# Transformer layer with window attention, retention, product-key experts and a gated projection

A Trainium2 kernel in raw Bass, and a series of changes to it. Each change is traced through the code, then its result is given.

The kernel runs one transformer layer over 576 tokens held feature-major, 512 of a prompt and 64 of eight short sequences. Weight blocks stream in by DMA, and each is split into a float32r high part by the scalar engine and a low part by the vector or GpSimd engine; the tensor engine adds three products per slice into two-slot rings of PSUM banks, `ring_a` and `ring_b`. Four norms sum squares on the tensor engine; in the first three the vector and scalar engines write the normalised slices as `h_hi` and `h_lo` through the small ring `hf`. Counting semaphores order everything: `s_raw`, `s_hi`, `s_lo` and `s_used` follow the weight blocks, `s_free_a` and `s_free_b` the ring read-outs, `h_done` the normalised slices. `Chain` orders the vector engine's own dependent instructions by counting them and waiting for the count.

## The inputs

The reference program's inputs, by name, type and shape:

~~~text
x_prompt: float32 [1, 512, 2048]
x_sample: float32 [8, 8, 2048]
cache_k_win: float32 [1, 8, 128, 4, 64]
cache_v_win: float32 [1, 8, 128, 4, 64]
state_ret: float32 [1, 8, 8, 64, 128]
p_prompt: float32 [1, 1, 512, 256]
p_sample: float32 [1, 8, 8, 256]
ln1: float32 [1, 2048]
w_in: float32 [1, 2048, 8704]
attn_sinks: float32 [1, 16]
ln_ret: float32 [1, 1024]
w_branch_attn: float32 [1, 1024, 2048]
w_branch_ret: float32 [1, 1024, 2048]
w_out: float32 [1, 2048, 2048]
ln2: float32 [1, 2048]
w_peer_query: float32 [1, 2048, 2048]
peer_sub_keys: float32 [1, 2, 128, 128]
peer_u: float32 [1, 16384, 2048]
peer_v: float32 [1, 16384, 2048]
ln_ple: float32 [1, 2048]
w_ple_gate: float32 [1, 2048, 2048]
w_ple_proj: float32 [1, 256, 2048]
ln_final: float32 [2048]
~~~

## The kernel

This version passes the check below. Parts that the changes do not touch are left out, as marked.

~~~python
from contextlib import ExitStack, contextmanager
import numpy as np
import concourse.bass as bass
from concourse import mybir
F32 = mybir.dt.float32
F32R = mybir.dt.float32r
U32 = mybir.dt.uint32
ALU = mybir.AluOpType
ACT = mybir.ActivationFunctionType
AX = mybir.AxisListType
P = 128
D = 2048
KD = D // P
NP_TOK, NB_S, NS_S = 512, 8, 8
T = NP_TOK + NB_S * NS_S
TH = T // 2
TT = 5
ROWS = [P] * 4 + [T - 4 * P]
HA, KVA, DA = 16, 4, 64
HR, DKR, DVR = 8, 64, 128
PH, NK, TOPK = 8, 128, 16
PAST = 2048
EPS = 1e-6
QA, KA, VA, QR, KR, VR = 0, 8, 10, 12, 16, 20
N_FEAT = 28
GR, GA, GB = 0, 8, 24
N_SPILL = 40
B_IN = 0
B_BR = B_IN + (N_FEAT + N_SPILL) * 2
B_O = B_BR + KD * 2
B_Q = B_O + KD * 2
B_U = B_Q + KD * 2
NCHUNK = NK
GRP = 4
NG = NCHUNK // GRP
GT = 48
NGT = T // GT
NPRE = 8
PRE = NPRE * GRP
PRE_A, PRE_B = PRE - NGT - 6, PRE - 6
B_V = B_U + PRE * 2
B_UV = B_V + (NPRE - 1) * 8
B_PG = B_U + 2 * NCHUNK * 2
N_BLOCKS = B_PG + 36
A_IN, A_BR = 0, N_FEAT
A_O = A_BR + 2 * KD
A_Q = A_O + KD
A_V = A_Q + KD
A_PG = A_V + NG * KD
R_IN, R_U = 0, N_SPILL
R_PG = R_U + NCHUNK
SCALE = DA ** -0.5
class Chain:
    def __init__(self, eng, sem):
        self.eng, self.sem, self.n, self.loops = eng, sem, 0, []
    def did(self, ins):
        ins.then_inc(self.sem, 1)
        self.n += 1
    def wait(self, back=0):
        v = self.n - back
        for reg, per in self.loops:
            v = reg * per + v
        self.eng.wait_ge(self.sem, v)
    @contextmanager
    def loop(self, count, per):
        with self.eng.Fori(0, count) as i:
            start = self.n
            self.loops.append((i, per))
            yield i
            self.loops.pop()
            assert self.n - start == per, (self.n - start, per)
        self.n = start + per * count
def at_step(base, loops, scale=1):
    v = base
    for reg, per in loops:
        v = reg * (per * scale) + v
    return v
def halves(ap):
    return ap.rearrange("p (a b) -> p a b", a=2)
def build(nc, d, o):
    ctx = ExitStack()
    with ctx:
        base = (nc.sbuf_base + 63) // 64 * 64
        limit = base + nc.sbuf_bytes_remaining - 64
        def at(name, shape, dt, offset):
            size = 4
            for s in shape[1:]:
                size *= s
            assert offset % 4 == 0 and base + offset + size <= limit, (name, offset, size, limit - base)
            return nc.alloc_sbuf_tensor_at(name, shape, dt, offset=base + offset)
        def run(start, *items):
            out = []
            for name, shape, dt in items:
                out.append(at(name, shape, dt, start))
                size = 4
                for s in shape[1:]:
                    size *= s
                start += (size + 31) // 32 * 32
            return out, start
        TB = T * 4
# ... lines 101 to 107 left out
        gsp = at("gsp", [P, 2, T], F32, e - 2 * TB)
        rA = e
        rX = rA
        rM = rA + KD * TB
        rH = rA + 38 * TB
        rZ = rH + 32 * TB
        x = at("x", [P, KD, T], F32, rX)
        h_hi = at("h_hi", [P, KD, T], F32R, rH)
        h_lo = at("h_lo", [P, KD, T], F32R, rH + KD * TB)
        (sq, hf), _ = run(rZ, ("sq", [P, 2, T], F32), ("hf", [P, 4, T], F32))
        feat = at("feat", [P, N_FEAT, T], F32, rA)
        (cos_t, sin_t, spill), e = run(rA + N_FEAT * TB, ("cos_t", [P, T], F32), ("sin_t", [P, T], F32),
                                       ("spill", [P, 2, T], F32))
        (pT, att, s_prompt, qx, rot_c, rot_s, qs), _ = run(
            rA + (N_FEAT + 2) * TB, ("pT", [P, 2, 4, P], F32), ("att", [P, 2, 2, P], F32),
            ("s_prompt", [P, 4, P], F32), ("qx", [P, 2, P], F32), ("rot_c", [P, T], F32), ("rot_s", [P, T], F32), ("qs", [P, NB_S, 2, 4 * NS_S], F32))
        (v_tok, k_tok, vr_tok, o_a, o_r), _ = run(
            rH, ("v_tok", [P, TT, 256], F32), ("k_tok", [P, TT, HR, DKR], F32), ("vr_tok", [P, TT, HR, DVR], F32),
            ("o_a", [P, 8, T], F32), ("o_r", [P, HR, T], F32))
        (ck, cv, mask_p, mask_c, mask_n, cross, kdec, mkd, sm, mx, sums, esink, den), _ = run(
            rZ, ("ck", [P, 2, 2, P], F32), ("cv", [P, 2, 256], F32), ("mask_p", [P, 256], F32),
            ("mask_c", [P, P], F32), ("mask_n", [P, NB_S, 64], F32), ("cross", [P, 4, 192], F32),
            ("kdec", [P, HR], F32), ("mkd", [P, HR, NB_S], F32), ("sm", [P, 2, 2, 256], F32),
            ("mx", [P, 2, 4], F32), ("sums", [P, 2, 2], F32), ("esink", [P, 2, 2], F32), ("den", [P, 2, 4], F32))
        (s0, intra, intra_s, kb), _ = run(
            rA + VR * TB, ("s0", [P, 2, NB_S, P], F32), ("intra", [P, HR, P], F32),
            ("intra_s", [P, HR, 64], F32), ("kb", [P, 2, NB_S, DKR], F32))
        (gn_d, gn_sq, gn_g, gn_ms, gn_rs), _ = run(
            rZ, ("gn_d", [P, 2, T], F32), ("gn_sq", [P, T], F32), ("gn_g", [P, 2, T], F32), ("gn_ms", [P, T], F32),
            ("gn_rs", [P, T], F32))
# ... lines 138 to 158 left out
        PS = ctx.enter_context(nc.psum_tensor("PS", [P, 8, 512], F32))
        def ring_a(t):
            return PS[:, 2 * (t % 2):2 * (t % 2) + 2, 0:TH]
        def ring_b(t):
            return PS[:, 4 + 2 * (t % 2):6 + 2 * (t % 2), 0:TH]
        names = """raw0 raw1 hi lo used free_a free_b vt const tab x0 x1 x2 x3 x_again kv0 kv1 s0a s0b gn0 gn1 gab0 gab1 gin0 gin1
# ... lines 165 to 170 left out
        S = {n: ctx.enter_context(nc.semaphore("s_" + n)) for n in names}
# ... lines 172 to 175 left out
        def _(sp):
            def loads(b0, b1):
                with sp.Fori(0, (b1 - b0) // 2) as i:
                    for u in range(2):
                        sp.wait_ge(s_lo, i * 2 + (b0 + u - 1))
                        sp.dma_start(raw[:, u].rearrange("p m c -> p (m c)"), d["w"][i * 2 + (b0 + u)]
                                     ).then_inc(s_raw[u], 16)
# ... lines 183 to 185 left out
            for n in range(KD // 2):
                sp.wait_ge(S["h_done"], 3 * KD + 2 * n + 2)
                sp.dma_start(o["y"][:, 2 * n:2 * n + 2], x[:, 2 * n:2 * n + 2]).then_inc(S["out"], 16)
            sp.wait_ge(S["out"], 16 * (KD // 2))
# ... lines 190 to 198 left out
        def _(pool):
# ... lines 200 to 260 left out
            def split(b, loops=()):
                pool.wait_ge(s_hi, at_step(b + 1, loops))
                nc.gpsimd.tensor_tensor(wlo[:, b % 2], raw[:, b % 2], whi[:, b % 2].bitcast(F32), ALU.subtract
                                        ).then_inc(s_lo, 1)
            def put(t, loops=()):
                bl, tl = [(r, 4) for r in loops], [(r, 2) for r in loops]
                split(B_U + 2 * t + 2, bl)
                split(B_U + 2 * t + 3, bl)
                pool.wait_ge(s_free_b, at_step(N_SPILL + t + 1, tl))
                pool.dma_start(d["asp"][at_step(t, tl)], gsp[:, t % 2]).then_inc(S[f"asp{t % 2}"], 16)
# ... lines 271 to 282 left out
            for u in range(2):
                pool.wait_ge(S[f"gput{u}"], 16 * (NGT // 2))
                pool.wait_ge(S[f"asp{u}"], 16 * (PRE // 2))
            def gates(q, u):
                pool.dma_start(g_in[:, u], d["g_scr"][:, :, bass.ds(q * 2, 2)].rearrange("b j i t -> j b i t")
                               ).then_inc(S[f"gin{u}"], 16)
            def acts(t, u):
                pool.wait_ge(S["gl"], t + 1)
                pool.dma_start(gl[:, u], d["asp"][t]).then_inc(S[f"gl{u}"], 16)
# ... lines 292 to 301 left out
            gates(PRE // 2, 0)
            pool.wait_ge(S["gl"], PRE + 2)
            gates(PRE // 2 + 1, 1)
            with pool.Fori(PRE // 4 + 1, NCHUNK // 4) as i:
                for u in range(2):
                    pool.wait_ge(S["gl"], i * 4 + 2 * u)
                    gates(i * 2 + u, u)
            pool.wait_ge(s_used, B_PG)
            pool.dma_start(p_raw[:], d["pT"]).then_inc(S["p"], 16)
        @block.scalar
        def _(act):
            def split(b, loops=()):
                act.wait_ge(s_raw[b % 2], at_step(16 * (b // 2 + 1), loops, 8))
                if b >= 2:
                    act.wait_ge(s_used, at_step(b - 1, loops))
                nc.scalar.activation(whi[:, b % 2], raw[:, b % 2], ACT.Copy).then_inc(s_hi, 1)
            def norm(r):
                with act.Fori(0, KD // 2) as i:
                    for u in range(2):
                        act.wait_ge(S["sqm"], i * 2 + (KD * r + u + 1))
                        nc.scalar.activation(sq[:, u], x[:, i * 2 + u], ACT.Square).then_inc(S["sq"], 1)
                roots(r)
            def roots(r):
                act.wait_ge(S["ms"], r + 1)
                nc.scalar.activation(rstd[:], rms_m[:], ACT.Sqrt).then_inc(S["rt"], 1)
                if r < 3:
                    with act.Fori(0, KD // 4) as i:
                        for u in range(4):
                            act.wait_ge(S["hf"], i * 4 + (KD * r + u + 1))
                            nc.scalar.activation(h_hi[:, i * 4 + u], hf[:, u], ACT.Copy).then_inc(S["hhi"], 1)
            split(0)
            split(1)
            for k in range(KD):
                if k % 4 == 0:
                    act.wait_ge(S[f"x{k // 4}"], 16)
                act.wait_ge(S["sqm"], k + 1)
                nc.scalar.activation(sq[:, k % 2], x[:, k], ACT.Square).then_inc(S["sq"], 1)
            roots(0)
            with act.Fori(0, N_FEAT) as i:
                split(2, [(i, 2)])
                split(3, [(i, 2)])
            def spilled(n, t0, func):
                def one(t, loops=()):
                    b = 2 * (N_FEAT + t)
                    split(b + 2, [(r, 4) for r in loops])
                    split(b + 3, [(r, 4) for r in loops])
                    if t >= 2:
                        act.wait_ge(S[f"spill{t % 2}"], at_step(16 * (t // 2), [(r, 1) for r in loops], 16))
                    nc.scalar.activation(halves(spill[:, t % 2]), ring_b(t), func).then_inc(s_free_b, 1)
                one(t0)
                one(t0 + 1)
# ... lines 353 to 357 left out
            act.wait_ge(S["const"], 160)
            nc.scalar.activation(nsink_q[:], sink_q[:], ACT.Copy, scale=-1.0).then_inc(S["as_e"], 1)
            nc.scalar.activation(nsink_r[:], sink_r[:], ACT.Copy, scale=-1.0).then_inc(S["as_e"], 1)
            for tt in range(TT):
                n = ROWS[tt]
                act.wait_ge(S["tr_v"], tt + 1)
                nc.scalar.activation(vr_tok[0:n, tt].rearrange("p (a h) v -> p a (h v)", a=2), PS[0:n, 6:8, :],
                                     ACT.Copy).then_inc(S["trf_v"], 1)
            def exps(n):
                act.wait_ge(S["as_m"], n + 1)
                w = 128 if n % 4 == 0 else 256
                for u in range(2):
                    nc.scalar.activation(sm[:, n % 2, u, 0:w], sm[:, n % 2, u, 0:w], ACT.Exp,
                                         bias=mx[:, n % 2, 2 + u:3 + u],
                                         accum_out=sums[:, n % 2, u:u + 1]).then_inc(S["as_e"], 1)
                    nc.scalar.activation(esink[:, n % 2, u:u + 1], sink_q[:, n // 4, u:u + 1], ACT.Exp,
                                         bias=mx[:, n % 2, 2 + u:3 + u]).then_inc(S["as_e"], 1)
            def copy_pt(n):
                act.wait_ge(S["as_t"], n + 1)
                if n >= 2:
                    act.wait_ge(S["as_o"], n - 1)
                k = 2 if n % 4 == 0 else 4
                nc.scalar.activation(pT[:, n % 2, 0:k], PS[:, 4 + n % 2, 0:128 * k].rearrange(
                    "p (a b) -> p a b", b=P), ACT.Copy).then_inc(S["as_tc"], 1)
            for u in range(2):
                act.wait_ge(S[f"spill{u}"], 16 * (N_SPILL // 2))
            for n in range(32 + 1):
                if n < 32:
# ... lines 386 to 388 left out
            def exps_s(b):
                act.wait_ge(S["bs_m"], b + 1)
                nc.scalar.activation(sm[:, b % 2, 0, 0:192], sm[:, b % 2, 0, 0:192], ACT.Exp,
                                     bias=mx[:, b % 2, 1:2], accum_out=sums[:, b % 2, 0:1]).then_inc(S["bs_e"], 1)
                nc.scalar.activation(esink[:, b % 2, 0:1], sink_r[:], ACT.Exp,
                                     bias=mx[:, b % 2, 1:2]).then_inc(S["bs_e"], 1)
# ... lines 395 to 427 left out
            def weights(b0, n, loops=()):
                with act.Fori(0, n) as j:
                    split(b0, [*loops, (j, 2)])
                    split(b0 + 1, [*loops, (j, 2)])
# ... lines 432 to 435 left out
            def gelu_out(t, loops=()):
                if t >= 2:
                    act.wait_ge(S[f"asp{t % 2}"], at_step(16 * (t // 2), loops, 16))
                nc.scalar.activation(halves(gsp[:, t % 2]), ring_b(t), ACT.Gelu).then_inc(s_free_b, 1)
            def plain(t, loops=()):
                bl = [(r, 4) for r in loops]
                split(B_U + 2 * t + 2, bl)
                split(B_U + 2 * t + 3, bl)
                gelu_out(t, [(r, 1) for r in loops])
# ... lines 445 to 476 left out
            weights(B_V + 2, 4 * (NPRE - 1))
            def chunks(b0, t0, loops=()):
                with act.Fori(0, GRP // 2) as j:
                    for u in range(2):
                        bl = [*[(r, 16 * n) for r, n in loops], (j, 4)]
                        tl = [*[(r, GRP * n) for r, n in loops], (j, 2)]
                        split(b0 + 2 * u + 2, bl)
                        split(b0 + 2 * u + 3, bl)
                        act.wait_ge(S["gl"], at_step(t0 + u + 1, tl))
                        nc.scalar.activation(halves(gl[:, u]), ring_b(u), ACT.Gelu).then_inc(s_free_b, 1)
            with act.Fori(0, (NG - NPRE) // 2) as i:
                for g in range(2):
# ... lines 489 to 491 left out
            weights(B_PG + 2, 2)
            act.wait_ge(s_free_a, A_PG)
            norm(2)
            with act.Fori(0, KD // 2 - 1) as i:
                for u in range(2):
                    split(B_PG + 6 + 2 * u, [(i, 4)])
                    split(B_PG + 7 + 2 * u, [(i, 4)])
                    act.wait_ge(S["pas"], i * 2 + (u + 1))
                    nc.scalar.activation(halves(sg[:, u]), ring_b(u), ACT.Sigmoid).then_inc(s_free_b, 1)
            for n in (KD - 2, KD - 1):
                if n == KD - 2:
                    split(N_BLOCKS - 2)
                    split(N_BLOCKS - 1)
                act.wait_ge(s_used, B_PG + 4 + 2 * n + 2)
                act.wait_ge(S["pas"], n + 1)
                nc.scalar.activation(halves(sg[:, n % 2]), ring_b(n), ACT.Sigmoid).then_inc(s_free_b, 1)
            act.wait_ge(S["pas"], KD + 2)
            norm(3)
        @block.vector
        def _(dve):
            ch = Chain(dve, S["chain"])
            v = nc.vector
            def split(b, loops=()):
                dve.wait_ge(s_hi, at_step(b + 1, loops))
                v.tensor_tensor(wlo[:, b % 2], raw[:, b % 2], whi[:, b % 2].bitcast(F32), ALU.subtract
                                ).then_inc(s_lo, 1)
            def hi_lo(src, hi, lo):
                ch.did(v.tensor_copy(hi, src))
                ch.wait()
                return v.tensor_tensor(lo, src, hi.bitcast(F32), ALU.subtract)
            def inverse_root(rstd=rstd, rms_m=rms_m):
                ch.did(v.reciprocal(rstd[:], rstd[:]))
                ch.wait()
                ch.did(v.tensor_tensor(rms_m[:], rms_m[:], rstd[:], ALU.mult))
                ch.wait()
                ch.did(v.tensor_tensor(rms_m[:], rms_m[:], rstd[:], ALU.mult))
                ch.wait()
                ch.did(v.tensor_scalar(rms_m[:], rms_m[:], -0.5, 1.5, ALU.mult, ALU.add))
                ch.wait()
                ch.did(v.tensor_tensor(rstd[:], rstd[:], rms_m[:], ALU.mult))
                ch.wait()
            def norm(r, split_too):
                dve.wait_ge(S["sqm"], KD * (r + 1) + 2)
                v.tensor_scalar(halves(rms_m[:]), PS[:, 4:6, 0:TH], 1.0 / D, EPS, ALU.mult, ALU.add
                                ).then_inc(S["ms"], 1)
                dve.wait_ge(S["rt"], r + 1)
                inverse_root()
                if split_too:
                    def scaled(k, u):
                        v.scalar_tensor_tensor(hf[:, u], x[:, k], lns[:, r, bass.ds(k, 1)], rstd[:], ALU.mult, ALU.mult
                                               ).then_inc(S["hf"], 1)
                    def low(k, u):
                        dve.wait_ge(S["hhi"], k + (KD * r + 1))
                        v.tensor_tensor(h_lo[:, k], hf[:, u], h_hi[:, k].bitcast(F32), ALU.subtract
                                        ).then_inc(S["h_done"], 1)
                    scaled(0, 0)
                    scaled(1, 1)
                    low(0, 0)
                    scaled(2, 2)
                    low(1, 1)
                    scaled(3, 3)
                    with dve.Fori(0, KD // 4 - 1) as i:
                        for u in range(4):
                            low(i * 4 + (u + 2), (u + 2) % 4)
                            dve.wait_ge(S["h_done"], i * 4 + (KD * r + u + 1))
                            scaled(i * 4 + (u + 4), u)
                    low(KD - 2, 2)
                    low(KD - 1, 3)
                else:
                    with dve.Fori(0, KD // 2) as i:
                        for u in range(2):
                            v.scalar_tensor_tensor(x[:, i * 2 + u], x[:, i * 2 + u], lns[:, r, bass.ds(i * 2 + u, 1)],
                                                   rstd[:], ALU.mult, ALU.mult).then_inc(S["h_done"], 1)
            def weights(b0, n, loops=()):
                with dve.Fori(0, n) as j:
                    split(b0, [*loops, (j, 2)])
                    split(b0 + 1, [*loops, (j, 2)])
# ... lines 569 to 572 left out
            with dve.Fori(0, N_FEAT // 2) as i:
                for u in range(2):
                    split(2 * u + 2, [(i, 4)])
                    split(2 * u + 3, [(i, 4)])
                    v.tensor_copy(halves(feat[:, i * 2 + u]), ring_a(u)).then_inc(s_free_a, 1)
            weights(2 * N_FEAT + 2, N_SPILL)
            dve.wait_ge(s_free_a, N_FEAT)
            dve.wait_ge(S["tab"], 16 * 8)
            ROPE = list(range(QA, KA + 2)) + list(range(QR, KR + 4))
            for r, f in enumerate(ROPE):
# ... lines 583 to 588 left out
                dve.wait_ge(S["rotf"], r + 1)
                v.tensor_tensor(feat[:, f], rot_c[:], rot_s[:], ALU.add).then_inc(S["rope"], 1)
                dve.wait_ge(S["rope"], r + 1)
            for tt in range(TT):
                n = ROWS[tt]
                dve.wait_ge(S["tr_a"], tt + 1)
                v.tensor_copy(v_tok[0:n, tt], PS[0:n, 4, 0:256]).then_inc(S["trf_a"], 1)
                dve.wait_ge(S["tr_k"], tt + 1)
                src = PS[0:n, 5, :].rearrange("p (h k) -> p h k", h=HR)
# ... lines 598 to 600 left out
                else:
                    v.tensor_copy(k_tok[0:n, tt], src).then_inc(S["trf_k"], 1)
            def a_mask(n):
                w = 128 if n % 4 == 0 else 256
# ... lines 605 to 613 left out
                ch.wait()
                v.tensor_tensor(mx[:, q, 2:4], mx[:, q, 0:2], nsink_q[:, n // 4], ALU.min).then_inc(S["as_m"], 1)
            def a_prob(n):
                w = 128 if n % 4 == 0 else 256
# ... lines 618 to 625 left out
            def a_out(n):
                dve.wait_ge(S["as_o"], n + 1)
                v.tensor_copy(o_a[:, n // 4, (n % 4) * P:(n % 4 + 1) * P], PS[:, 6 + n % 2, 0:P]
                              ).then_inc(S["as_of"], 1)
# ... lines 630 to 668 left out
            def b_out(b):
                dve.wait_ge(S["bs_o"], b + 1)
                v.tensor_copy(o_a[:, :, NP_TOK + 8 * b:NP_TOK + 8 * b + 8],
                              PS[:, 6 + b % 2, 0:64].rearrange("p (g s) -> p g s", s=8)).then_inc(S["bs_of"], 1)
# ... lines 673 to 733 left out
            def centred(h):
                dve.wait_ge(S["gn_mu"], h + 1)
                b = 4 * (h % 2)
                v.scalar_tensor_tensor(halves(gn_d[:, h % 2]), PS[:, b:b + 2, 0:TH], -1.0 / DVR, halves(o_r[:, h]),
                                       ALU.mult, ALU.add).then_inc(S["gn_dd"], 1)
            def variance(h):
                dve.wait_ge(S["gn_v"], h + 1)
                b = 4 * (h % 2) + 2
                v.tensor_scalar(halves(gn_var[h % 2][:]), PS[:, b:b + 2, 0:TH], 1.0 / DVR, EPS, ALU.mult, ALU.add
                                ).then_inc(S["gn_vv"], 1)
# ... lines 744 to 785 left out
            def query(t, loops=()):
                bl = [(r, 4) for r in loops]
                split(B_Q + 2 * t + 2, bl)
                split(B_Q + 2 * t + 3, bl)
                if t or loops:
                    dve.wait_ge(S["sc_mm"], at_step(t, [(r, 2) for r in loops]))
                v.tensor_copy(halves(qf[:, t % 2]), ring_a(t)).then_inc(s_free_a, 1)
            def settled():
                ch.wait()
                dve.sem_inc(S["passed"], 1)
# ... lines 796 to 877 left out
                                gmx[0:n, tt].unsqueeze(2).broadcast_to([n, PH, TOPK]), ALU.mult
                                ).then_inc(S["ft_g"], 1)
            for tt, n in enumerate(ROWS):
                dve.wait_ge(S["tr_g"], tt + 1)
                v.tensor_copy(gij_t[:, tt * P:tt * P + n], PS[:, tt % 4, 0:384].rearrange("p (c t) -> p t c", c=3)[:, 0:n]
                              ).then_inc(S["trf_g"], 1)
            dve.wait_ge(S["trf_g"], TT)
            with ch.loop(NGT // 2, 2 * (1 + 12 * 7)) as i:
                for u in range(2):
                    ch.wait()
                    ch.did(v.tensor_copy(oh_cur[:, u], gij_t[:, bass.ds(i * (2 * GT) + GT * u, GT)]))
                    ch.wait()
                    for n in range(12):
                        dve.wait_ge(S["g_mm"], i * 24 + (12 * u + n + 1))
                        for k in range(4):
                            cur = oh_cur[:, u, 4 * n + k]
                            ch.did(v.tensor_scalar(oh_j[:, n % 2, k], iota[:], cur[:, 2:3], None, ALU.is_equal))
                            last = v.tensor_scalar(oh_i[:, n % 2, k], iota[:], cur[:, 1:2], cur[:, 0:1],
                                                   ALU.is_equal, ALU.mult)
# ... lines 897 to 912 left out
            def from_dram(par, c, g0, loops=()):
                dve.wait_ge(S[f"gl{c % 2}"], at_step(16 * (2 * g0 + c // 2 + 1), loops, 32))
                gated(par, c, g0, loops)
            def chunks(par, b0, g0, loops=()):
                bl, tl = [(r, 16 * n) for r, n in loops], [(r, GRP * n) for r, n in loops]
                for c in range(GRP):
                    t = GRP * g0 + c
                    split(b0 + 2 * c + 2, bl)
                    split(b0 + 2 * c + 3, bl)
                    dve.wait_ge(s_free_b, at_step(N_SPILL + t + 1, tl))
                    gated(par, c, g0, loops)
            def values_beside(g, loops=()):
                bl, tl = [(r, 8 * n) for r, n in loops], [(r, KD * n) for r, n in loops]
                if g or loops:
                    dve.wait_ge(s_free_a, at_step(A_V + KD * g, tl))
                for j in range(4):
                    for s in range(2):
                        dve.wait_ge(S["vt"], at_step(8 * g + 2 * j + s + 1, bl))
                        xt = halves(x[:, 4 * j + 2 * s])
                        v.tensor_tensor(xt, xt, ring_a(0), ALU.add).then_inc(s_free_a, 1)
                        dve.wait_ge(s_used, at_step(B_V + 8 * g + 2 * j + s + 1, bl))
                        xt = halves(x[:, 4 * j + 2 * s + 1])
                        v.tensor_tensor(xt, xt, ring_a(1), ALU.add).then_inc(s_free_a, 1)
                        split(B_V + 8 * g + 2 * j + s + 2, bl)
                    from_dram((g + 1) % 2, j, g + 1, loops)
            def values(b0, g0, loops=()):
                bl, tl = [(r, 16 * n) for r, n in loops], [(r, KD * n) for r, n in loops]
                vl = [(r, 8 * n) for r, n in loops]
                dve.wait_ge(s_free_a, at_step(A_V + KD * g0, tl))
                dve.sem_inc(S["passed"], 1)
                with dve.Fori(0, 4) as j:
# ... lines 944 to 968 left out
            for q in range(4):
                for m in range(4):
                    if m < 3:
                        dve.wait_ge(S["vt"], 8 * NG + 3 * q + m + 1)
                    else:
                        dve.wait_ge(s_used, B_PG + q + 1)
                        split(B_PG + q + 2)
                    v.tensor_copy(halves(proj[:, 4 * q + m]), ring_a(m)).then_inc(s_free_a, 1)
            dve.wait_ge(s_free_a, A_PG + KD)
            norm(2, True)
            dve.sem_inc(S["pas"], 2)
            def ple(t, loops=(), more=True):
                bl, tl = [(r, 4) for r in loops], [(r, 2) for r in loops]
                if more:
                    split(B_PG + 4 + 2 * t + 2, bl)
                    split(B_PG + 4 + 2 * t + 3, bl)
                dve.wait_ge(s_free_b, at_step(N_SPILL + NCHUNK + t + 1, tl))
                n = at_step(t, tl)
                ch.did(v.tensor_tensor(proj[:, n], proj[:, n], sg[:, t % 2], ALU.mult))
                ch.wait()
                v.tensor_tensor(x[:, n], x[:, n], proj[:, n], ALU.add).then_inc(S["pas"], 1)
            with ch.loop(KD // 2 - 1, 2) as i:
                for u in range(2):
# ... lines 992 to 997 left out
        def _(pe):
            mm = nc.tensor.matmul
            def tile(dst, w, slot_k, xh, xl, ks, first, last, at=0):
                slot, m, kt = slot_k
                wh = whi[:, slot].rearrange("p (m k) c -> p m k c", k=kt)
                wl = wlo[:, slot].rearrange("p (m k) c -> p m k c", k=kt)
                for n, k in enumerate(ks):
                    for r, (w, xx) in enumerate(((wh, xh), (wh, xl), (wl, xh))):
                        for a in range(2):
                            ins = mm(dst[:, a], w[:, m, at + n], xx[:, k, a * TH:(a + 1) * TH],
                                     start=first and n == 0 and r == 0,
                                     stop=last and n == len(ks) - 1 and r == 2)
                return ins
            def full_tile(dst, b, xh, xl, loops=(), h0=None):
                for s in range(2):
                    pe.wait_ge(s_lo, at_step(b + s + 1, loops))
                    if h0 is not None:
                        for k in range(8):
                            pe.wait_ge(S["h_done"], h0 + 8 * s + k + 1)
                            ins = tile(dst, None, ((b + s) % 2, 0, 8), xh, xl, [8 * s + k], s + k == 0,
                                       s * k == 7, at=k)
                        ins.then_inc(s_used, 1)
                        continue
                    tile(dst, None, ((b + s) % 2, 0, 8), xh, xl, range(8 * s, 8 * s + 8), s == 0, s == 1
                         ).then_inc(s_used, 1)
            def norm(r):
                for k in range(KD):
                    pe.wait_ge(S["sq"], KD * r + k + 1)
                    for a in range(2):
                        ins = mm(PS[:, 4 + a, 0:TH], ones[:], sq[:, k % 2, a * TH:(a + 1) * TH],
                                 start=k == 0, stop=k == KD - 1)
                    ins.then_inc(S["sqm"], 1)
            pe.wait_ge(S["const"], 160)
            pe.sem_inc(S["sqm"], 2)
            norm(0)
            def project(ring, s_free, f0, h0, b0, n):
                for t in range(2):
                    if f0:
                        pe.wait_ge(s_free, f0 + t - 1)
                    full_tile(ring(t), b0 + 2 * t, h_hi, h_lo, h0=None if t else h0)
                with pe.Fori(1, n // 2) as i:
                    for u in range(2):
                        pe.wait_ge(s_free, i * 2 + (f0 + u - 1))
                        full_tile(ring(u), b0 + 2 * u, h_hi, h_lo, [(i, 4)])
            project(ring_a, s_free_a, 0, 0, B_IN, N_FEAT)
            project(ring_b, s_free_b, 0, None, B_IN + 2 * N_FEAT, N_SPILL)
            ROPE = list(range(QA, KA + 2)) + list(range(QR, KR + 4))
            pe.wait_ge(s_free_a, A_BR)
            pe.wait_ge(s_free_b, N_SPILL)
            for r, f in enumerate(ROPE):
                if r >= 2:
                    pe.wait_ge(S["rotf"], r - 1)
                for a in range(2):
                    ins = mm(PS[:, 2 * (r % 2) + a, 0:TH], swap[:], feat[:, f, a * TH:(a + 1) * TH],
                             start=True, stop=True)
# ... lines 1053 to 1198 left out
            for t in range(4):
                pe.wait_ge(S["st_at"] if t else S["rt_at"], t if t else 16)
                for u in range(2):
                    r = slice(64 * u, 64 * u + 64)
# ... lines 1203 to 1215 left out
                if t:
                    pe.wait_ge(S["st_sf"], 2 * t)
                else:
                    pe.wait_ge(S["rt_sf"], 16)
                for q in range(2):
# ... lines 1221 to 1224 left out
                    ins.then_inc(S["st_s"], 1)
                pe.wait_ge(S["st_at"], t + 1)
                pe.wait_ge(S["ro_c"], 16 + t)
                for u in range(2):
                    ins = mm(PS[:, 2 + u, 0:64], vr_tok[0:64, 4, 2 * t + u], att[0:64, t % 2, u, 0:64],
                             start=True, stop=True)
                ins.then_inc(S["st_o"], 1)
            pe.wait_ge(S["ro_c"], 20)
            pe.wait_ge(S["st_of"], 4)
            pe.wait_ge(S["st_at"], 4)
            pe.wait_ge(S["st_sf"], 8)
            for h in range(HR + 1):
                if h < HR:
                    if h >= 2:
                        pe.wait_ge(S["gn_dd"], h - 1)
                    for a in range(2):
                        ins = mm(PS[:, 4 * (h % 2) + a, 0:TH], ones[:], o_r[:, h, a * TH:(a + 1) * TH],
                                 start=True, stop=True)
                    ins.then_inc(S["gn_mu"], 1)
                if h >= 1:
                    pe.wait_ge(S["gn_q"], h)
                    if h >= 3:
                        pe.wait_ge(S["gn_vv"], h - 2)
                    for a in range(2):
                        ins = mm(PS[:, 4 * ((h - 1) % 2) + 2 + a, 0:TH], ones[:], gn_sq[:, a * TH:(a + 1) * TH],
                                 start=True, stop=True)
                    ins.then_inc(S["gn_v"], 1)
            pe.wait_ge(S["oab"], 8)
            pe.wait_ge(S["gn_done"], HR)
            for m in range(2):
                for r, (xh, xl) in enumerate(((oa_hi, oa_lo), (or_hi, or_lo))):
                    b = B_BR + 2 * m + r
                    pe.wait_ge(s_free_a, A_BR + 2 * m + r - 1)
                    pe.wait_ge(s_lo, b + 1)
                    tile(ring_a(r), None, (r, 0, 8), xh, xl, range(8), True, True).then_inc(s_used, 1)
            with pe.Fori(2, KD) as m:
                for r, (xh, xl) in enumerate(((oa_hi, oa_lo), (or_hi, or_lo))):
                    pe.wait_ge(s_free_a, m * 2 + (A_BR + r - 1))
                    pe.wait_ge(s_lo, m * 2 + (B_BR + r + 1))
                    tile(ring_a(r), None, (r, 0, 8), xh, xl, range(8), True, True).then_inc(s_used, 1)
            pe.wait_ge(S["m_done"], KD)
            project(ring_a, s_free_a, A_O, None, B_O, KD)
            norm(1)
            def query(t, loops=()):
                pe.wait_ge(s_free_a, at_step(A_Q + t - 1, [(r, 2) for r in loops]))
                full_tile(ring_a(t), B_Q + 2 * t, h_hi, h_lo, [(r, 4) for r in loops],
                          None if t or loops else KD)
            def scores(t, loops=()):
                l2 = [(r, 2) for r in loops]
                pe.wait_ge(s_free_a, at_step(A_Q + t + 1, l2))
                pe.wait_ge(S["sc_f"], at_step(t + 1, l2))
                for tt, n in enumerate(ROWS):
                    ins = mm(PS[0:n, 6 + tt // 4, (tt % 4) * NK:(tt % 4 + 1) * NK], qf[:, t % 2, tt * P:tt * P + n],
                             sub_k[:, t % 2], start=True, stop=True)
                ins.then_inc(S["sc_mm"], 1)
            pe.sem_inc(S["sc_mm"], 1)
# ... lines 1281 to 1288 left out
            def plain(t, loops=()):
                pe.wait_ge(s_free_b, at_step(N_SPILL + t - 1, [(r, 2) for r in loops]))
                full_tile(ring_b(t), B_U + 2 * t, h_hi, h_lo, [(r, 4) for r in loops])
            plain(0)
            pe.wait_ge(S["sc_f"], KD + 1)
            plain(1)
            with pe.Fori(0, PRE_A // 2 - 1) as i:
                for u in range(2):
                    plain(2 + u, [i])
            pe.wait_ge(s_free_a, A_V)
            for tt, n in enumerate(ROWS):
                pe.wait_ge(S["ft_g"], tt + 1)
# ... lines 1301 to 1306 left out
            with pe.Fori(0, NGT // 2) as i:
                for c in range(2):
                    t, n = PRE_A + c, 12 * c
                    pe.wait_ge(s_free_b, i * 2 + (N_SPILL + t - 1))
                    for s in range(2):
                        pe.wait_ge(s_lo, i * 4 + (B_U + 2 * t + s + 1))
# ... lines 1313 to 1329 left out
            pe.wait_ge(S["g_ev"], T // 4 + 2)
            def chunks(b0, g0, loops=()):
                bl, tl = [(r, 16 * n) for r, n in loops], [(r, GRP * n) for r, n in loops]
                with pe.Fori(0, GRP // 2) as j:
                    for u in range(2):
                        pe.wait_ge(s_free_b, at_step(N_SPILL + GRP * g0 + u - 1, [*tl, (j, 2)]))
                        full_tile(ring_b(u), b0 + 2 * u, h_hi, h_lo, [*bl, (j, 4)])
            def values(par, b0, g0, loops=(), per=16):
                bl, tl = [(r, per * n) for r, n in loops], [(r, KD * n) for r, n in loops]
                pe.wait_ge(S["a_rdy"], at_step(GRP * (g0 + 1), [(r, GRP * n) for r, n in loops]))
                pe.sem_inc(S["passed_pe"], 1)
                with pe.Fori(0, 4) as j:
                    for s in range(2):
                        pe.wait_ge(s_lo, at_step(b0 + s + 1, [*bl, (j, 2)]))
                        for m in range(2):
                            pe.wait_ge(s_free_a, at_step(A_V + KD * g0 + 2 * s + m - 1, [*tl, (j, 4)]))
                            tile(ring_a(m), None, (s, m, GRP), a_hi[:, par], a_lo[:, par], range(GRP), True, True
                                 ).then_inc(S["vt"] if m == 0 else s_used, 1)
# ... lines 1348 to 1355 left out
            values(1, B_PG - 8, NG - 1)
            pe.wait_ge(S["p_done"], 2)
            for q in range(4):
                pe.wait_ge(s_lo, B_PG + q + 1)
                for m in range(4):
                    pe.wait_ge(s_free_a, A_PG + 4 * q + m - 1)
                    tile(ring_a(m), None, (q % 2, m, 2), p_hi, p_lo, range(2), True, True
                         ).then_inc(S["vt"] if m < 3 else s_used, 1)
            norm(2)
            project(ring_b, s_free_b, N_SPILL + NCHUNK, 2 * KD, B_PG + 4, KD)
            norm(3)
def _tables():
    f = np.float32
    t = {}
    t["ones"] = np.ones((P, P), f)
    t["ident"] = np.eye(P, dtype=f)
    sw = np.zeros((P, P), f)
    for p in range(P):
        if p % 64 < 32:
            sw[p + 32, p] = -1.0
        else:
            sw[p - 32, p] = 1.0
    t["swap"] = sw
    t["iota"] = np.tile(np.arange(P, dtype=f), (P, 1))
    inv = (10000.0 ** (-np.arange(0, DA, 2) / DA)).astype(f)
    pos = np.concatenate([np.arange(NP_TOK), PAST + np.tile(np.arange(NS_S), NB_S)]).astype(f)
    ang = (pos[None, :] * inv[:, None]).astype(f)
    t["cos"] = np.tile(np.cos(ang), (4, 1)).astype(f)
    t["sin"] = np.tile(np.sin(ang), (4, 1)).astype(f)
    i, k = np.arange(P)[:, None], np.arange(256)[None, :]
    t["mask_p"] = np.where((k >= i) & (k <= i + P), 0.0, -1e30).astype(f)
    s = np.arange(P)[:, None] % NS_S
    t["mask_c"] = np.where(np.arange(P)[None, :] >= s, 0.0, -1e30).astype(f)
    j = np.arange(64)[None, None, :]
    b = np.arange(NB_S)[None, :, None]
    t["mask_n"] = np.where((j // NS_S == b) & (j % NS_S <= s[:, :, None]), 0.0, -1e30).astype(f)
    lg = np.log1p(-np.exp2(-5.0 - np.arange(HR, dtype=f))).astype(f)
    jj, ii = np.arange(P)[:, None, None], np.arange(P)[None, None, :]
    t["intra"] = np.where(ii >= jj, np.exp(np.maximum(ii - jj, 0).astype(f) * lg[None, :, None]), 0).astype(f)
    jj, ii = np.arange(64)[:, None, None], np.arange(64)[None, None, :]
    same = (jj // 8 == ii // 8) & (ii >= jj)
    t["intra_s"] = np.zeros((P, HR, 64), f)
    t["intra_s"][:64] = np.where(same, np.exp(np.maximum(ii - jj, 0).astype(f) * lg[None, :, None]), 0)
    head = 2 * np.arange(4)[None, :] + np.arange(P)[:, None] // 64
    step = np.concatenate([np.arange(P), np.tile(np.arange(NS_S), NB_S)]).astype(f) + f(1)
    t["cross"] = np.exp(step[None, None, :] * lg[head][:, :, None]).astype(f)
    t["kdec"] = np.exp((P - 1 - np.arange(P, dtype=f))[:, None] * lg[None, :]).astype(f)
    t["mkd"] = np.zeros((P, HR, NB_S), f)
    r = np.arange(64)
    t["mkd"][:64] = np.where((r // 8)[:, None, None] == np.arange(NB_S)[None, None, :],
                             np.exp((NS_S - 1 - r % 8).astype(f)[:, None] * lg[None, :])[:, :, None], 0)
    t["cdec"] = np.stack([np.exp(f(P) * lg[head]), np.exp(f(NS_S) * lg[head])], 1).astype(f)
    return t
def _lay(w, kt, mt):
    K, M = w.shape
    a = w.reshape(K // (P * kt), kt, P, M // (P * mt), mt, P)
    return a.transpose(3, 0, 2, 4, 1, 5).reshape(-1, P, mt * kt * P)
def kernel(**inputs):
# ... lines 1414 to 1432 left out
    def feature_major(a, b, k):
        both = np.concatenate([a.reshape(-1, k * P), b.reshape(-1, k * P)])
        return both.T.reshape(k, P, T).transpose(1, 0, 2)
    sinks = g["attn_sinks"][0]
    arrays = dict(
# ... lines 1438 to 1440 left out
        sink_q=np.tile(sinks[heads].reshape(1, 8, 2), (P, 1, 1)), sink_r=np.repeat(sinks, 8)[:, None],
# ... lines 1442 to 1451 left out
    for n, a in arrays.items():
        d[n] = nc.dram_tensor("in_" + n, a.shape, mybir.dt.from_np(a.dtype), kind="ExternalInput").ap()
    for n, s in outs.items():
        o[n] = nc.dram_tensor("out_" + n, s, F32, kind="ExternalOutput").ap()
    d["spill"] = nc.dram_tensor("spill_scr", (N_SPILL, P, T), F32, kind="Internal").ap()
    d["asp"] = nc.dram_tensor("act_scr", (PRE, P, T), F32, kind="Internal").ap()
    d["g_scr"] = nc.dram_tensor("gate_scr", (NGT, P, NK, GT), F32, kind="Internal").ap()
# ... lines 1459 to 1462 left out
    def window(a):
        return a.reshape(2, DA, 2, -1).transpose(3, 2, 0, 1).reshape(-1, KVA, DA)
# ... lines 1465 to 1472 left out
~~~

## The check

Each version is built for the chip and then run in the instruction-level simulator with its race detector on. The run must end, and the outputs must be finite and agree with the reference within bounds. A version can fail by a data race (a PSUM bank conflict among them), a semaphore race, a deadlock, NaN or inf, wrong values, a read of memory that it has not written, or a refusal by the build. The simulator fills memory that was never written with NaN and refuses most reads of bytes that still belong to an earlier tile.

## Change 1, to the kernel above

~~~diff
--- before.py
+++ after.py
@@ -884,7 +884,6 @@
             dve.wait_ge(S["trf_g"], TT)
             with ch.loop(NGT // 2, 2 * (1 + 12 * 7)) as i:
                 for u in range(2):
-                    ch.wait()
                     ch.did(v.tensor_copy(oh_cur[:, u], gij_t[:, bass.ds(i * (2 * GT) + GT * u, GT)]))
                     ch.wait()
                     for n in range(12):
~~~

The change removes the `ch.wait()` that stood before each `tensor_copy` into `oh_cur[:, u]` in the gate loop on the vector engine. Two things are to be checked: whether each write of `oh_cur[:, u]` is ordered after the comparisons that read that half one pass earlier, and whether the first writes of `oh_cur` are ordered after every earlier access to the same bytes.

Half `u` of `oh_cur` is read by its own pass through `cur = oh_cur[:, u, 4 * n + k]`, twelve groups of four, and is next written one trip of `ch.loop` later. Between the two lies the other half's pass, which issues its own `tensor_copy` and then the remaining `ch.wait()`. That copy is queued behind every comparison on half `u`. The Trainium skill's page "PSUM — Partial Sum Buffer" states that VectorE's queue is strict FIFO, so the copy's increment covers those comparisons, counted among the `12 * 7` or not. The rewrite is issued after that wait, so it is ordered.

Ahead of the first trip, `dve.wait_ge(S["trf_g"], TT)` waits for the five copies into `gij_t`, the last vector instructions before the loop. The chain is raised only by vector instructions given to `ch.did`, and all of those are queued ahead of the copies. The removed wait covered nothing more, since other engines never raise the chain. A wait also adds nothing to `ch.n`, so the loop's count assertion holds.

Verdict: it passes the check.

Result: the version passed the check.

## Change 2, on top of change 1

~~~diff
--- before.py
+++ after.py
@@ -114,7 +114,7 @@
         x = at("x", [P, KD, T], F32, rX)
         h_hi = at("h_hi", [P, KD, T], F32R, rH)
         h_lo = at("h_lo", [P, KD, T], F32R, rH + KD * TB)
-        (sq, hf), _ = run(rZ, ("sq", [P, 2, T], F32), ("hf", [P, 4, T], F32))
+        (sq, hf), _ = run(rZ, ("sq", [P, 2, T], F32), ("hf", [P, 2, T], F32))
         feat = at("feat", [P, N_FEAT, T], F32, rA)
         (cos_t, sin_t, spill), e = run(rA + N_FEAT * TB, ("cos_t", [P, T], F32), ("sin_t", [P, T], F32),
                                        ("spill", [P, 2, T], F32))
@@ -325,10 +325,10 @@
                 act.wait_ge(S["ms"], r + 1)
                 nc.scalar.activation(rstd[:], rms_m[:], ACT.Sqrt).then_inc(S["rt"], 1)
                 if r < 3:
-                    with act.Fori(0, KD // 4) as i:
-                        for u in range(4):
-                            act.wait_ge(S["hf"], i * 4 + (KD * r + u + 1))
-                            nc.scalar.activation(h_hi[:, i * 4 + u], hf[:, u], ACT.Copy).then_inc(S["hhi"], 1)
+                    with act.Fori(0, KD // 2) as i:
+                        for u in range(2):
+                            act.wait_ge(S["hf"], i * 2 + (KD * r + u + 1))
+                            nc.scalar.activation(h_hi[:, i * 2 + u], hf[:, u], ACT.Copy).then_inc(S["hhi"], 1)
             split(0)
             split(1)
             for k in range(KD):
@@ -545,18 +545,14 @@
                         v.tensor_tensor(h_lo[:, k], hf[:, u], h_hi[:, k].bitcast(F32), ALU.subtract
                                         ).then_inc(S["h_done"], 1)
                     scaled(0, 0)
-                    scaled(1, 1)
-                    low(0, 0)
-                    scaled(2, 2)
-                    low(1, 1)
-                    scaled(3, 3)
-                    with dve.Fori(0, KD // 4 - 1) as i:
-                        for u in range(4):
-                            low(i * 4 + (u + 2), (u + 2) % 4)
-                            dve.wait_ge(S["h_done"], i * 4 + (KD * r + u + 1))
-                            scaled(i * 4 + (u + 4), u)
-                    low(KD - 2, 2)
-                    low(KD - 1, 3)
+                    with dve.Fori(0, KD // 2 - 1) as i:
+                        scaled(i * 2 + 1, 1)
+                        low(i * 2, 0)
+                        scaled(i * 2 + 2, 0)
+                        low(i * 2 + 1, 1)
+                    scaled(KD - 1, 1)
+                    low(KD - 2, 0)
+                    low(KD - 1, 1)
                 else:
                     with dve.Fori(0, KD // 2) as i:
                         for u in range(2):
@@ -1249,7 +1245,7 @@
                                  start=True, stop=True)
                     ins.then_inc(S["gn_v"], 1)
             pe.wait_ge(S["oab"], 8)
-            pe.wait_ge(S["gn_done"], HR)
+            pe.wait_ge(S["gn_vv"], HR)
             for m in range(2):
                 for r, (xh, xl) in enumerate(((oa_hi, oa_lo), (or_hi, or_lo))):
                     b = B_BR + 2 * m + r
~~~

The change cuts `hf` to two slots, reorders `scaled` and `low` around them without the `h_done` wait, and starts the branch tiles on `gn_vv` instead of `gn_done`. Two things are to be checked: whether each `scaled` overwrites an `hf` slot only after all its readers have finished, and whether `or_hi` and `or_lo` are complete when `gn_vv` reaches `HR`.

Slot 0 of `hf` takes slices 0, 2, 4 and so on. Slice 0 is read by the scalar copy into `h_hi` and by `low(i * 2, 0)` at `i` = 0; the next writer is `scaled(i * 2 + 2, 0)`, directly behind that `low`. The last wait before the write is inside `low`: `dve.wait_ge(S["hhi"], k + (KD * r + 1))`, at 1. It proves the scalar copy, which had waited for `hf` at 1, and through it `scaled(0, 0)`. The scalar reader is covered.

The vector reader is not. `low` raises `h_done` on finishing, and no vector line waits for it before the write. The Trainium skill's page "VectorE: DVE Perf Modes" calls the drain between vector ops no data-visibility fence. The write of slot 0 races the read by `low`.

`gn_vv` counts `variance`, which writes `gn_var`. Head 7 is normalised from that result, so its `or_hi` and `or_lo` come later, yet `range(8)` reads them. This second fault lies in the group norm, after the first norm, so `hf` is met first.

Verdict: it fails with a data race.

Result: the version failed with a data race.

~~~text
RaceCondition: Single-core race (core 0)
WRITE(hf_71) without proper synchronization with prior op READ(hf_71) which is DVE instruction #11, but this WRITE is only synchronized with DVE instructions through #9.
Prior Instruction I-2173 : DVE TensorTensor out=[dt.float32r@h_lo_69_set:R[DVE_tmp_2180][[9216, 128], [1, 576]]] in=[dt.float32@hf_71_set:[[1152, 128], [1, 576]], dt.float32@h_hi_68_set:R[DVE_tmp_2178][[9216, 128], [1, 576]]] op=AluOpType.subtract  update:S[s_h_done]++1
[cut]
~~~

## Change 3, to the kernel above

~~~diff
--- before.py
+++ after.py
@@ -1250,7 +1250,7 @@
                                  start=True, stop=True)
                     ins.then_inc(S["gn_v"], 1)
             pe.wait_ge(S["oab"], 8)
-            pe.wait_ge(S["gn_done"], HR)
+            pe.wait_ge(S["gn_vv"], HR)
             for m in range(2):
                 for r, (xh, xl) in enumerate(((oa_hi, oa_lo), (or_hi, or_lo))):
                     b = B_BR + 2 * m + r
~~~

The change makes the tensor engine wait for `gn_vv` instead of `gn_done` to reach `HR` before the branch tiles. Two things are to be checked: whether `or_hi` and `or_lo` are written for every head before a tile reads them, and whether the banks of `ring_a` have been read out by `centred` and `variance` before a tile overwrites them.

`gn_vv` is raised by `variance`, whose output is `gn_var[h % 2]`. A head is normalised from that value, so head 7 of `or_hi` and `or_lo` is written by instructions behind `variance(7)`, the eighth increment. The tile at `m` = 0, `r` = 1 runs `range(8)` over `or_hi` and `or_lo`, head 7 included. Its other waits are old. `s_free_a` at 28 was met by the 28 `feat` copies. `s_lo` at 138 was met by `weights(2 * N_FEAT + 2, N_SPILL)`, which splits blocks 58 to 137. The `oab` wait, by its name, serves the attention pair. Nothing orders the read of head 7 after its write.

`ring_a` occupies banks 0 to 3. With `b = 4 * (h % 2)`, even heads put sums in banks 0 and 1 and squares in banks 2 and 3; odd heads use banks 4 to 7. `gn_vv` at 8 includes `variance(6)`, and the squares it reads are those of `centred(6)`, so both reads of these banks are over. The banks are safe, but the branch tile reads `or_hi` while the vector engine may still be writing it.

Verdict: it fails with a data race.

Result: the version failed with a data race.

~~~text
RaceCondition: Single-core race (core 0)
READ(or_hi_112) without proper synchronization with prior op WRITE(or_hi_112) which is DVE instruction #797, but this READ is only synchronized with DVE instructions through #789.
Prior Instruction I-3603 : DVE TensorCopy wait:S[s_chain]>=312 out=[dt.float32r@or_hi_112_set+4032:[[4608, 128], [1, 576]]] in=[dt.float32@gn_d_105_set+576:[[1152, 128], [1, 576]]]  update:S[s_chain]++1
Current Instruction I-8231 :  PE Matmult out=[dt.float32@PS_set+1024:[[4096, 128], [1, 288]]] in=[dt.float32r@or_hi_112_set+4032:[[4608, 128], [1, 288]], dt.float32r@w_hi_50_set+1920:[[2048, 128], [1, 128]]] start_tensor_calc=False stop_tensor_calc=False tile_size=(128, 128) tile_position=(0, 0) 
~~~
